# A change to a kernel

A Trainium2 kernel in raw Bass. Each change is traced through the code before it is run; then its result is given, and at the end why.

## The inputs

From the reference program:

~~~python
D_MODEL = 1024
BATCH = 1
SEQ = 1024
DEPTH = 1
MEM_LEN = 256
D_MIX = D_MODEL
D_SSD = D_MIX // 2
SSD_HEAD_DIM = 64
SSD_HEADS = D_SSD // SSD_HEAD_DIM
SSD_GROUPS = 2
SSD_STATE = 128
CONV_WIDTH = 4
CHUNK = 128
D_XBC = D_SSD + 2 * SSD_GROUPS * SSD_STATE
D_DIFF = D_MIX - D_SSD
DIFF_HEAD_DIM = 64
DIFF_HEADS = D_DIFF // (2 * DIFF_HEAD_DIM)
Q_BLOCK = 128
ROPE_THETA = 10000.0
D_IN = D_SSD + D_XBC + SSD_HEADS + 3 * D_DIFF
MEM_HEADS = 4
MEM_HEAD_DIM = D_MODEL // MEM_HEADS
D_FF = 4 * D_MODEL
NORM_EPS = 1e-6
kernel_name = "hybrid_ssd_diffattn_memxattn_sqrelu"
~~~

The reference program's inputs, by name, type and shape:

~~~text
x: float32 [1, 1024, 1024]
mem: float32 [1, 256, 1024]
positions: int32 [1, 1024]
norm_mix_pre: float32 [1, 1024]
norm_mix_post: float32 [1, 1024]
norm_mem_q: float32 [1, 1024]
norm_mem_kv: float32 [1, 1024]
norm_mem_post: float32 [1, 1024]
norm_mlp_pre: float32 [1, 1024]
norm_mlp_post: float32 [1, 1024]
w_in: float32 [1, 1024, 3080]
conv_w: float32 [1, 4, 1, 1024]
conv_b: float32 [1, 1024]
dt_bias: float32 [1, 8]
a_log: float32 [1, 8]
d_skip: float32 [1, 8]
ssd_norm_w: float32 [1, 512]
lambda_q1: float32 [1, 64]
lambda_k1: float32 [1, 64]
lambda_q2: float32 [1, 64]
lambda_k2: float32 [1, 64]
subln_w: float32 [1, 128]
w_out: float32 [1, 1024, 1024]
w_mq: float32 [1, 1024, 1024]
w_mk: float32 [1, 1024, 1024]
w_mv: float32 [1, 1024, 1024]
w_mo: float32 [1, 1024, 1024]
w_up: float32 [1, 1024, 4096]
w_down: float32 [1, 4096, 1024]
~~~

## The kernel

This version passes the check below. Parts that the changes do not touch are left out, as marked.

~~~python
import math
from contextlib import ExitStack
import concourse.bass as bass
import numpy as np
from concourse import mybir
F32 = mybir.dt.float32
F32R = mybir.dt.float32r
BF16 = mybir.dt.bfloat16
I32 = mybir.dt.int32
ALU = mybir.AluOpType
ACT = mybir.ActivationFunctionType
AX = mybir.AxisListType
P = 128
T = 1024
D = 1024
NT = T // P
KD = D // P
MEM = 256
MT = MEM // P
D_SSD = 512
XBC = 1024
SSD_H = 8
# ... lines 23 to 30 left out
UC = 256
# ... lines 32 to 40 left out
PROJ = [("xbc", 4, 4), ("dt", 2, 0), ("v", 8, 2), ("q", 8, 2), ("k", 8, 2), ("z", 8, 2),
        ("mk", 2, 4), ("mv", 2, 4), ("wo", 8, 4), ("mq", 4, 4), ("mo", 8, 4)]
def proj_tables():
    first, unit, steps, u = {}, {}, [], 0
    for name, per, n in PROJ:
        first[name], unit[name] = len(steps), u
        steps += [(name, s) for s in range(per * max(n, 1))]
        u += n
    return first, unit, steps, u
STEP0, UNIT0, STEPS, N_UNITS = proj_tables()
PER_UNIT = {name: per for name, per, _ in PROJ}
XBC_ORDER = [(0, 0), (1, 0), (0, 1), (1, 1)] + [(m, half) for m in range(2, KD) for half in range(2)]
XBC_CONV = {2: 0, 3: 1, **{2 * m + 1: m for m in range(2, KD)}}
OUT_ORDER = ([(u, i) for u in range(2) for i in range(NT)] + [(2, 0), (2, 1), (2, 2)]
             + [x for i in range(NT - 3) for x in ((3, i), (2, i + 3))] + [(3, i) for i in range(NT - 3, NT)])
# ... lines 56 to 67 stand in the diff
for _a, _b in (("wo", "q"), ("mo", "mlp")):
    for _t in range(NT + 2):
        POWS += [(_b, _t - 2)] * (_t >= 2) + [(_a, _t)] * (_t < NT)
        SQUARES += [(_a, _t)] * (_t < NT) + [(_b, _t - 1)] * (1 <= _t <= NT)
POWS += [("down", i) for i in range(NT)]
SQUARES += [("down", i) for i in range(NT)]
SQ = {what: n for n, what in enumerate(SQUARES)}
POW = {what: n for n, what in enumerate(POWS)}
COL = {}
for _what in POWS:
    COL[_what] = sum(DH if x[0] == "o" else 1 for x in COL)
N_COLS = len(POWS) + NT * (DH - 1)
def build(nc, t, out):
    ctx = ExitStack()
    with ctx:
# ... lines 83 to 101 left out
        oph = at("oph", "OPH", 0, [P, KD, T], F32R)
        opl = at("opl", "OPL", 0, [P, KD, T], F32R)
# ... lines 104 to 132 left out
        memh = at("memh", "TMP", 0, [P, KD, MEM], F32R)
        meml = at("meml", "MISC", 0, [P, KD, MEM], F32R)
        m_in = at("m_in", "OPL", 0, [P, 2, D])
        h_mem = at("h_mem", "OPL", 8192, [P, 2, D])
        m_junk = at("m_junk", "OPL", 16384, [P, D])
        kmt = at("kmt", "V", 0, [P, KD, MEM])
        vm = at("vm", "V", 8192, [P, MT, D])
# ... lines 140 to 143 left out
        mprobs_t = at("mprobs_t", "TMP", 8192, [P, 2, MH * MT, P])
# ... lines 145 to 152 left out
        dts = [at(f"dts{n}", "MISC", 3072 + 256 * n, [P, NT, SSD_H]) for n in range(9)]
        ncum = dts[3]
# ... lines 155 to 157 left out
        ident = small("ident", [P, P])
# ... lines 159 to 185 left out
        ps = ctx.enter_context(nc.psum_tensor("ps", [P, 8, 512], F32))
# ... lines 187 to 205 left out
        dt_v, dt_s = sem("dt_v"), sem("dt_s")
# ... lines 207 to 214 left out
        ex_done = [sem(f"ex_done{c}") for c in range(2)]
# ... lines 216 to 219 left out
        ms_done, mmx_done, mex_done, mn_done = sem("ms_done"), sem("mmx_done"), sem("mex_done"), sem("mn_done")
        mt_done, mt_ev, mo_done, mo_hi, mo_lo = (sem(n) for n in ("mt_done", "mt_ev", "mo_done", "mo_hi", "mo_lo"))
# ... lines 222 to 226 left out
        cols = {"xbc": (w_in, COL_XBC), "v": (w_in, COL_V), "q": (w_in, COL_Q), "k": (w_in, COL_K),
                "z": (w_in, COL_Z), "mk": (t["w_mk"][0], 0), "mv": (t["w_mv"][0], 0),
                "wo": (t["w_out"][0], 0), "mq": (t["w_mq"][0], 0), "mo": (t["w_mo"][0], 0)}
# ... lines 230 to 242 left out
        def split_at(name, s):
            if name in ("wo", "mo"):
# ... lines 245 to 253 left out
        def unit_end(u):
# ... lines 255 to 260 left out
            if name in ("wo", "mo"):
                return pj_done, STEP0[name] + OUT_UNIT_END[u - UNIT0[name]]
            return pj_done, STEP0[name] + (u - UNIT0[name] + 1) * PER_UNIT[name]
        BRANCH = {"wo": 0, "mo": 1, "down": 2}
# ... lines 265 to 272 left out
        def _(sp):
            def load_half(q, src):
                if q >= 2:
                    sp.wait_ge(w_lo, q - 1)
                sp.dma_start(raw[:, q % 2, :], src).then_inc(raw_loaded[q % 2], 16)
# ... lines 278 to 294 left out
            for name, _, units in PROJ:
                for u in range(units):
                    for half in range(2):
# ... lines 298 to 302 left out
                        src = unit_source(name, u, half)
                        load_half(q, src)
# ... lines 305 to 325 left out
        def _(pool):
            g = nc.gpsimd
            g.memset(ident[:], 0.0).then_inc(pool_c, 1)
            g.memset(mhalf[:], -0.5).then_inc(pool_c, 1)
            pool.wait_ge(pool_c, 2)
            g.affine_select(out=ident[:], in_=ident[:], compare_op=ALU.not_equal, fill=1.0, base=0,
# ... lines 332 to 352 left out
            def pow_step(what):
                w = 4 if what[0] == "o" else 1
                pool.wait_ge(ms_ready, POW[what] + 1)
                src, dst = pow_cols(what, w)
                g.tensor_tensor(dst, src, mhalf[:, 0:w], ALU.pow).then_inc(rms_ready, 1)
# ... lines 358 to 364 left out
            for what in POWS[4:]:
                kind, i = what
                if what == ("down", 0):
                    resid_ready(pool, "mo", POOL_TILES - 1)
                    resid_ready(pool, "mo", NT - 1)
                    g.memset(proj_out[:], 0.0).then_inc(acc_done, 4)
                if kind in ("wo", "mo") and 1 <= i <= POOL_TILES:
# ... lines 372 to 377 left out
        def _(act):
# ... lines 379 to 384 left out
            def slot_free(u):
                if u >= 2:
                    sem_of, n = unit_end(u - 2)
                    act.wait_ge(sem_of, n)
            def split_hi(q):
                act.wait_ge(raw_loaded[q % 2], 16 * (q // 2 + 1))
                slot_free(q // 2)
                s.activation(wh[:, (q // 2) % 2, (q % 2) * 1024:(q % 2 + 1) * 1024], raw[:, q % 2, :],
                             ACT.Copy).then_inc(w_hi, 1)
            def square(what, src, dst, scale=1.0):
                if SQ[what]:
                    act.wait_ge(sq_done, SQ[what])
                s.activation(dst, src, ACT.Square, scale=scale, accum_out=stat[:, COL[what]:COL[what] + 1]).then_inc(sq_done, 1)
# ... lines 398 to 404 stand in the diff
            act.dma_start(pos_i[0:NT, :], t["positions"][0].rearrange("(i p) -> i p", p=P)).then_inc(rows_loaded, 16)
            act.dma_start(conv_rows[0:4 * KD, :], t["conv_w"][0, :, 0].rearrange("w (m p) -> (w m) p", p=P)
                          ).then_inc(rows_loaded, 16)
            act.dma_start(conv_rows[4 * KD:5 * KD, :], t["conv_b"][0].rearrange("(m p) -> m p", p=P)
                          ).then_inc(rows_loaded, 16)
            def in_square(i):
                act.wait_ge(x_loaded[i % 4], 16 * (i // 4 + 1))
                square(("in", i), x_in[:, i % 4, :], junk[:])
            def in_hi(i):
                tr_hi(TR_IN + i, oph[:, :, i * P:(i + 1) * P])
            for i in range(4):
                in_square(i)
                if i >= 2:
# ... lines 418 to 456 left out
            for half in range(2):
                g = STEP0["dt"] + half
                act.wait_ge(pj_done, g + 1)
                s.activation(dt_rows[0:SSD_H, half * 512:(half + 1) * 512], ps[0:SSD_H, g % 3, :], ACT.Copy).then_inc(ev["dt"], 1)
            silu(6)
            silu(7)
            act.wait_ge(small_loaded, N_SMALL)
            act.wait_ge(dt_v, 1)
            after(s.activation(dts[1][:], dts[0][:], ACT.Abs))
            s.activation(dts[2][:], dts[1][:], ACT.Exp, scale=-1.0).then_inc(dt_s, 1)
            act.wait_ge(dt_v, 2)
            s.activation(dts[4][:], dts[3][:], ACT.Ln).then_inc(dt_s, 1)
# ... lines 469 to 478 stand in the diff
                    act.wait_ge(ssd_m, c)
                    act.wait_ge(ssd_b, c)
                s.activation(b_cb[:], ps[:, 5, :].rearrange("p (k c) -> p k c", k=4), ACT.Copy).then_inc(ssd_bcb, 1)
                both = ps[:, 6:8, :].rearrange("p b (h l) -> p (b h) l", h=4)
                for h in range(SSD_H):
                    ins = s.activation(decay[:, h, :], both[:, h, :], ACT.Exp, bias=ncum[:, c, h:h + 1])
                ins.then_inc(ssd_exp, 1)
            def rope_evac(st, name):
                dst, base_n = (qt, 0) if name == "q" else (kt, 16)
                u, i = st // NT, st % NT
                act.wait_ge(rt_done, base_n + st + 1)
                s.activation(dst[:, 2 * u:2 * u + 2, i * P:(i + 1) * P],
                             ps[:, 3, 0:UC].rearrange("p (k c) -> p k c", k=2), ACT.Copy,
                             scale=0.125 if name == "q" else 1.0).then_inc(rt_ev, 1)
            for n in range(Y_DONE + NT):
                name, st = STEPS[STEP0["v"] + n] if n < 64 else (None, 0)
                g = STEP0["v"] + n
                if name == "v":
                    u, i = st // NT, st % NT
                    act.wait_ge(pj_done, g + 1)
                    s.activation(vt[:, i, u * UC:(u + 1) * UC], ps[:, g % 3, 0:UC], ACT.Copy).then_inc(ev["v"], 1)
                if name == "z":
                    act.wait_ge(pj_done, g + 1)
                    if st >= 2:
                        act.wait_ge(gate_done, st - 1)
                    elif st == 0:
                        act.wait_ge(ssd_b, NT)
                    s.activation(silu_z[:, st % 2, :], ps[:, g % 3, 0:UC], ACT.Silu).then_inc(ev["z"], 1)
# ... lines 507 to 512 stand in the diff
                    rope_evac((n - 18) % 16, "q" if n - 2 < 32 else "k")
                if n >= Y_DONE:
                    i = n - Y_DONE
                    act.wait_ge(gate_done, NT + i + 1)
# ... lines 517 to 522 stand in the diff
                if n >= 2:
                    act.wait_ge(comb_done, n - 1) if c else act.wait_ge(pt_done, n - 1)
                src = ps[:, 2 * c:2 * c + 2, :].rearrange("p b k -> p (b k)")
                s.activation(probs[:, n % 2, c, 0:keys], src[:, 0:keys], ACT.Exp, bias=nmax[:, n % 2, c:c + 1],
                             accum_out=sums[:, n % 4, c:c + 1]).then_inc(ex_done[c], 1)
            act.wait_ge(pj_done, STEP0["z"] + 16)
            for i in range(MT):
                act.dma_start(m_in[:, i, :], t["mem"][0][i * P:(i + 1) * P, :]).then_inc(x_loaded[i], 16)
            act.wait_ge(ssd_b, NT)
            act.dma_start(gain_b[:], rows(t["norm_mem_kv"][0:1, :])).then_inc(gain_b_loaded, 16)
            act.dma_start(gain_a[:], rows(t["norm_mix_post"][0:1, :])).then_inc(gain_a_loaded, 16)
            for n in range(NS + 3):
                if n < NS:
                    attn_exp(n, 0)
                    attn_exp(n, 1)
                if n in (6, 7):
                    act.wait_ge(x_loaded[n - 6], 16 * 3)
                    square(("mem", n - 6), m_in[:, n - 6, :], m_junk[:])
                if n >= 1 and n - 1 < NS:
                    k = n - 1
                    i = steps[k][0]
                    act.wait_ge(pt_done, k + 1)
                    if k >= 2:
                        act.wait_ge(pv_done, k - 1)
# ... lines 547 to 552 stand in the diff
                    act.wait_ge(pv_done, k + 1)
                    o = ps[:, 6 + k % 2, 0:P]
                    s.activation(mix[:, 4 + h, i * P:(i + 1) * P], o, ACT.Copy, scale=recs[:, k % 4, 0:1])
                    if k >= 4:
                        act.wait_ge(o_ev, k - 3)
                    elif k == 0:
# ... lines 559 to 566 stand in the diff
                name, st = STEPS[STEP0["mk"] + n]
                g = STEP0["mk"] + n
                for q in split_at(name, st):
                    split_hi(q)
                act.wait_ge(pj_done, g + 1)
                dst = kmt[:, st, :] if name == "mk" else vm[:, st % MT, (st // MT) * UC:(st // MT + 1) * UC]
                s.activation(dst, ps[:, g % 3, 0:UC], ACT.Copy).then_inc(ev[name], 1)
                if n % 2:
                    i = n // 2
                    tr_hi(TR_MIX + i, oph[:, :, i * P:(i + 1) * P])
            for i in range(NT):
                act.dma_start(resid[:, i, :], t["x"][0][i * P:(i + 1) * P, :]).then_inc(resid_loaded, 16)
            def out_proj(name, nxt, tr0):
                def norm_hi(i):
                    tr_hi(tr0 + i, oph[:, :, i * P:(i + 1) * P])
                st = 0
                for k in range(NT + 1):
                    while k < NT and st <= OUT_COMPLETE[k]:
                        u, i = OUT_ORDER[st]
                        g = STEP0[name] + st
                        act.wait_ge(pj_done, g + 1)
                        s.activation(proj_out[:, i, u * UC:(u + 1) * UC], ps[:, g % 3, 0:UC], ACT.Copy).then_inc(ev[name], 1)
                        for q in split_at(name, st):
                            split_hi(q)
                        st += 1
                    if k < NT:
                        act.wait_ge(ev[name], st)
                        square((name, k), proj_out[:, k, :], junk[:])
                    if k >= 3:
                        norm_hi(k - 3)
                    if 1 <= k <= NT:
                        resid_ready(act, name, k - 1)
                        square((nxt, k - 1), resid[:, k - 1, :], junk[:])
                norm_hi(6)
                norm_hi(7)
            out_proj("wo", "q", TR_Q)
            act.wait_ge(h_ready, TR_Q + NT)
# ... lines 604 to 613 left out
            for n in range(NT + 2):
                if n < NT:
# ... lines 616 to 618 left out
                    src = ps[:, 2 * (n % 2):2 * (n % 2) + 2, :].rearrange("p b (h m) -> p (b h) m", h=2)
                    for h in range(MH):
                        ins = s.activation(mprobs[:, n % 2, h, :], src[:, h, :], ACT.Exp, bias=mmax[:, n % 2, h:h + 1],
                                           accum_out=msum[:, n % 2, h:h + 1])
                    ins.then_inc(mex_done, 1)
# ... lines 624 to 630 left out
                if n >= 2:
                    k = n - 2
                    act.wait_ge(mo_done, k + 1)
                    s.activation(oph[:, :, k * P:(k + 1) * P], ps[:, 6:8, :].rearrange("p b (h m) -> p (b h) m", h=4),
                                 ACT.Copy).then_inc(mo_hi, 1)
            out_proj("mo", "mlp", TR_MLP)
            act.wait_ge(h_ready, TR_MLP + NT)
            act.dma_start(gain_a[:], rows(t["norm_mlp_post"][0:1, :])).then_inc(gain_a_loaded, 16)
            def relu_sq(done, sq_free, st, par):
                f, half = st % 2, st // 2
                act.wait_ge(up_done, done)
# ... lines 642 to 644 left out
                act.wait_ge(relu_done, done)
# ... lines 646 to 673 left out
        def _(dve):
# ... lines 675 to 677 left out
                n_dv[0] += 1
                ins.then_inc(dv, 1)
                dve.wait_ge(dv, n_dv[0])
            def split_lo(q):
                dve.wait_ge(w_hi, q + 1)
                part = (slice(None), (q // 2) % 2, slice((q % 2) * 1024, (q % 2 + 1) * 1024))
                v.tensor_tensor(wl[part], raw[:, q % 2, :], wh[part].bitcast(F32), ALU.subtract).then_inc(w_lo, 1)
            def mean(what, n, w=1):
                c = stat[:, COL[what]:COL[what] + w]
                v.tensor_scalar(c, c, 1.0 / n, EPS, ALU.mult, ALU.add).then_inc(ms_ready, 1)
            def squares(what):
                dve.wait_ge(sq_done, SQ[what] + 1)
            def tr_lo(n, dst_h, dst_l):
# ... lines 691 to 697 stand in the diff
                v.scalar_tensor_tensor(dst, src, rms[:, COL[what]:COL[what] + 1], gain, ALU.mult, ALU.mult).then_inc(h_ready, 1)
            def in_mean(i):
                squares(("in", i))
                mean(("in", i), D)
            def in_norm(i):
                if i >= 2:
                    dve.wait_ge(tr_done, 2 * (i - 1))
                if i == 0:
                    dve.wait_ge(gain_b_loaded, 16)
                normalise(("in", i), i, x_in[:, i % 4, :], gain_b[:], h_in[:, i % 2, :])
            def in_lo(i):
                tr_lo(i, oph[:, :, i * P:(i + 1) * P], opl[:, :, i * P:(i + 1) * P])
            for i in range(4):
# ... lines 711 to 772 left out
            after(v.tensor_tensor(dts[0][:], ps[:, 3, 0:64].rearrange("p (c h) -> p c h", h=SSD_H),
                                  heads8[:, 0, :].unsqueeze(1).to_broadcast([P, NT, SSD_H]), ALU.add))
            v.tensor_scalar(dts[3][:], dts[0][:], 0.0, None, ALU.max).then_inc(dt_v, 1)
            dve.wait_ge(dt_s, 1)
            after(v.tensor_scalar(dts[5][:], dts[3][:], 0.0, None, ALU.add))
            after(v.tensor_scalar(dts[3][:], dts[2][:], 1.0, None, ALU.add))
            v.tensor_scalar(dts[6][:], dts[3][:], -1.0, None, ALU.add).then_inc(dt_v, 1)
            dve.wait_ge(dt_v, 2)
            after(v.tensor_scalar(dts[7][:], dts[6][:], 1e-30, None, ALU.max))
            after(v.reciprocal(dts[7][:], dts[7][:]))
            after(v.tensor_tensor(dts[7][:], dts[7][:], dts[2][:], ALU.mult))
            dve.wait_ge(dt_s, 3)
            after(v.tensor_tensor(dts[7][:], dts[7][:], dts[4][:], ALU.mult))
            after(v.scalar_tensor_tensor(dts[8][:], dts[6][:], 0.0, dts[2][:], ALU.is_equal, ALU.mult))
            after(v.tensor_tensor(dts[7][:], dts[7][:], dts[8][:], ALU.add))
            after(v.tensor_tensor(dts[0][:], dts[7][:], dts[5][:], ALU.add))
            v.scalar_tensor_tensor(dts[1][:], dts[0][:], -1.0,
# ... lines 790 to 792 left out
            cum, end = dts[5], dts[6]
# ... lines 794 to 798 left out
            v.tensor_tensor(dts[2][:], end[:], cum[:], ALU.subtract).then_inc(dt_v, 1)
            dve.wait_ge(dt_s, 7)
            after(v.tensor_tensor(lam[:, 4:5], lam[:, 3:4], lam[:, 2:3], ALU.subtract))
            after(v.tensor_scalar(lam[:, 4:5], lam[:, 4:5], -LAMBDA_INIT, None, ALU.add))
            dt, e_cum, e_end, dt_end = dts[0], dts[4], dts[7], dts[2]
            after(v.tensor_tensor(dt_end[:], dt[:], dts[8][:], ALU.mult))
# ... lines 805 to 836 left out
            def rope(st, name, g):
# ... lines 838 to 844 left out
                src = ps[:, g % 3, 0:UC].rearrange("p (a h c) -> p a h c", a=4, h=2)
                dst = roped[:, n % 2, :].rearrange("p (a h c) -> p a h c", a=4, h=2)
                tmp = rope_b[:].rearrange("p (a h c) -> p a h c", a=4, h=2)
                spread_t = lambda tab: tab[:, i, :].unsqueeze(1).to_broadcast([P, 4, HALF_DIM])
                for h in range(2):
                    v.tensor_tensor(dst[:, :, h, :], src[:, :, h, :], spread_t(cos_t), ALU.mult)
                if n:
                    dve.wait_ge(rope_done, n)
                v.tensor_tensor(tmp[:, :, 0, :], src[:, :, 1, :], spread_t(nsin_t), ALU.mult)
                v.tensor_tensor(tmp[:, :, 1, :], src[:, :, 0, :], spread_t(sin_t), ALU.mult).then_inc(ev[name], 1)
# ... lines 855 to 864 left out
            for n in range(64):
# ... lines 866 to 877 left out
                if n in SSD_FIRST:
                    ssd_first(SSD_FIRST[n])
# ... lines 880 to 888 left out
            NS = len(steps)
            def attn_max(n, c):
                keys = (steps[n][0] + 1) * P
                dve.wait_ge(s_done[c], n + 1)
                if n >= 2:
                    dve.wait_ge(ex_done[c], n - 1)
                src = ps[:, 2 * c:2 * c + 2, :].rearrange("p b k -> p (b k)")
                v.tensor_reduce(nmax[:, n % 2, c:c + 1], src[:, 0:keys], AX.X, ALU.max, negate=True).then_inc(mx_done[c], 1)
            def attn_comb(n):
                keys = (steps[n][0] + 1) * P
                dve.wait_ge(ex_done[0], n + 1)
                dve.wait_ge(ex_done[1], n + 1)
# ... lines 901 to 911 left out
                dve.wait_ge(rms_ready, POW[("o", i)] + 1)
                for h in range(DH):
                    o = mix[:, 4 + h, i * P:(i + 1) * P]
                    ins = v.scalar_tensor_tensor(o, o, rms[:, COL[("o", i)] + h:COL[("o", i)] + h + 1], sub_w[:], ALU.mult, ALU.mult)
                ins.then_inc(h_ready, 1)
            for n in range(NS + 7):
                if n < NS:
                    attn_max(n, 0)
                if 1 <= n <= NS:
                    attn_comb(n - 1)
                if n < NS:
                    attn_max(n, 1)
                if n < 3:
# ... lines 925 to 930 stand in the diff
                        mean(("mem", i), D)
                if n == 9:
                    dve.wait_ge(gain_b_loaded, 32)
                    for i in range(MT):
                        normalise(("mem", i), TR_MEM + i, m_in[:, i, :], gain_b[:], h_mem[:, i, :])
                if n >= 9 and (n - 9) % 4 == 0 and (n - 9) // 4 < NT:
# ... lines 937 to 944 stand in the diff
                    split_lo(q)
                if n % 2:
                    i = n // 2
                    tr_lo(TR_MIX + i, oph[:, :, i * P:(i + 1) * P], opl[:, :, i * P:(i + 1) * P])
            def scale_branch(name, i):
                dve.wait_ge(rms_ready, POW[(name, i)] + 1)
                v.scalar_tensor_tensor(proj_out[:, i, :], proj_out[:, i, :], rms[:, COL[(name, i)]:COL[(name, i)] + 1],
                                       gain_a[:], ALU.mult, ALU.mult).then_inc(scaled, 1)
                if i >= POOL_TILES:
                    dve.wait_ge(scaled, NT * BRANCH[name] + i + 1)
                    v.tensor_tensor(resid[:, i, :], resid[:, i, :], proj_out[:, i, :], ALU.add).then_inc(resid_v, 1)
            def out_proj(name, nxt, tr0):
                def norm(i):
                    if i >= 2:
                        dve.wait_ge(tr_done, 2 * (tr0 + i - 1))
                    resid_ready(dve, name, i)
                    normalise((nxt, i), tr0 + i, resid[:, i, :], gain_b[:], h_tok[:, i % 2, :])
                def norm_lo(i):
                    tr_lo(tr0 + i, oph[:, :, i * P:(i + 1) * P], opl[:, :, i * P:(i + 1) * P])
                st = 0
                for k in range(NT + 2):
                    if k >= 2:
                        squares((nxt, k - 2))
                        mean((nxt, k - 2), D)
                    if k == 1:
                        dve.wait_ge(gain_a_loaded, 48 if name == "wo" else 64)
                        dve.wait_ge(gain_b_loaded, 48 if name == "wo" else 64)
                        dve.wait_ge(resid_loaded, 16 * NT)
                    if 1 <= k <= NT:
                        scale_branch(name, k - 1)
                    if k >= 2:
                        norm(k - 2)
                    while k < NT and st <= OUT_COMPLETE[k]:
                        for q in split_at(name, st):
                            split_lo(q)
                        st += 1
                    if k < NT:
                        squares((name, k))
                        mean((name, k), D)
                    if k >= 3:
                        norm_lo(k - 3)
                norm_lo(7)
            out_proj("wo", "q", TR_Q)
# ... lines 988 to 990 left out
            for n in range(NT + 3):
                if n >= 3:
                    k = n - 3
                    dve.wait_ge(mo_hi, k + 1)
                    v.tensor_tensor(opl[:, :, k * P:(k + 1) * P], ps[:, 6:8, :].rearrange("p b (h m) -> p (b h) m", h=4),
                                    oph[:, :, k * P:(k + 1) * P].bitcast(F32), ALU.subtract).then_inc(mo_lo, 1)
                if n < NT:
                    dve.wait_ge(ms_done, n + 1)
                    if n >= 2:
                        dve.wait_ge(mex_done, n - 1)
                    src = ps[:, 2 * (n % 2):2 * (n % 2) + 2, :].rearrange("p b (h m) -> p (b h) m", h=2)
                    v.tensor_reduce(mmax[:, n % 2, :], src, AX.X, ALU.max, negate=True).then_inc(mmx_done, 1)
                if 1 <= n <= NT:
                    k = n - 1
                    dve.wait_ge(mex_done, k + 1)
# ... lines 1006 to 1008 left out
            out_proj("mo", "mlp", TR_MLP)
# ... lines 1010 to 1068 left out
        def _(pe):
            te = nc.tensor
            def three(o, lh, ll, rh, rl, first, last):
                te.matmul(o, lh, rh, start=first, stop=False)
                te.matmul(o, lh, rl, start=False, stop=False)
                return te.matmul(o, ll, rh, start=False, stop=last)
# ... lines 1075 to 1078 left out
            def token_step(name, st, lh, ll, tile, unit=None):
                g, u = STEP0[name] + st, UNIT0[name] + (st // PER_UNIT[name] if unit is None else unit)
                bank_free(pe, g)
                unit_ready(u)
                for k in range(KD):
                    ins = three(ps[:, g % 3, 0:UC], lh[:, k, tile * P:(tile + 1) * P], ll[:, k, tile * P:(tile + 1) * P],
                                wcols(wh, u % 2, k), wcols(wl, u % 2, k), k == 0, k == KD - 1)
                ins.then_inc(pj_done, 1)
            def feature_step(name, st, rh, rl, f, c0, n):
                per = PER_UNIT[name]
                g, u = STEP0[name] + st, UNIT0[name] + st // per
                bank_free(pe, g)
                unit_ready(u)
                for k in range(KD):
                    ins = three(ps[:, g % 3, 0:n], wcols(wh, u % 2, k, f * P, P), wcols(wl, u % 2, k, f * P, P),
                                rh[:, k, c0:c0 + n], rl[:, k, c0:c0 + n], k == 0, k == KD - 1)
                ins.then_inc(pj_done, 1)
            def transpose_tile(n, src):
                if n >= 2:
                    pe.wait_ge(lo_done, 2 * (n - 1))
# ... lines 1099 to 1105 stand in the diff
                transpose_tile(TR_IN + i, lambda k: h_in[:, i % 2, k * P:(k + 1) * P])
            in_tile(0)
            in_tile(1)
            pe.wait_ge(rows_loaded, 48)
            pe.wait_ge(pos_ready, 1)
            te.transpose(ps[:, 3, 0:5 * KD], conv_rows[0:5 * KD, :], ident[0:5 * KD, 0:5 * KD])
            te.transpose(ps[:, 3, 64:64 + NT], pos_rows[0:NT, :], ident[0:NT, 0:NT]).then_inc(rows_tr, 1)
            in_tile(2)
            in_tile(3)
            for st in range(16):
                f, half = XBC_ORDER[st]
# ... lines 1117 to 1125 stand in the diff
                bank_free(pe, g)
                for k in range(KD):
                    tok = slice(half * 512, (half + 1) * 512)
                    cols8 = slice(k * SSD_H, k * SSD_H + P)
                    ins = three(ps[:, g % 3, :], wdt_h[:, cols8], wdt_l[:, cols8], oph[:, k, tok], opl[:, k, tok],
                                k == 0, k == KD - 1)
                ins.then_inc(pj_done, 1)
            def dt_transpose():
                pe.wait_ge(ev["dt"], 2)
                for i in range(NT):
                    ins = te.transpose(ps[:, 3, i * SSD_H:(i + 1) * SSD_H], dt_rows[0:SSD_H, i * P:(i + 1) * P],
                                       ident[0:SSD_H, 0:SSD_H])
                ins.then_inc(dt_tr, 1)
            da = dts[1]
            def sums_of_da():
# ... lines 1141 to 1143 left out
                te.matmul(ps[:, 4, 0:64], tri[:], da_all, start=True, stop=True)
                te.matmul(ps[:, 4, 64:128], ones[:], da_all, start=True, stop=True).then_inc(cum_done, 1)
            def ssd_products(c):
                tok = slice(c * P, (c + 1) * P)
                pe.wait_ge(silu_done, KD)
                pe.wait_ge(dt_v, 3)
# ... lines 1150 to 1153 left out
                for k in range(4):
                    te.transpose(ps[:, 4, k * P:(k + 1) * P], mix[:, k, tok], ident[:])
                for gr in range(2):
                    te.transpose(ps[:, 5, gr * P:(gr + 1) * P], mix[:, 4 + gr, tok], ident[:])
                for gr in range(2):
                    te.matmul(ps[:, 5, (2 + gr) * P:(3 + gr) * P], mix[:, 4 + gr, tok], mix[:, 6 + gr, tok],
                              start=True, stop=True)
                for b in range(2):
                    te.matmul(ps[:, 6 + b, :], ident_b[:], mask_s[:].rearrange("p a l -> p (a l)"), start=True, stop=False)
                    for h in range(4):
                        hh = 4 * b + h
                        ins = te.matmul(ps[:, 6 + b, h * P:(h + 1) * P], da[:, c, hh:hh + 1].to_broadcast([P, P]), tri[:],
                                        start=False, stop=h == 3)
                ins.then_inc(ssd_a, 1)
            def ssd_outputs(c):
                pe.wait_ge(ssd_m, c + 1)
                pe.wait_ge(ssd_x, 3 * c + 3)
                for h in range(SSD_H):
                    te.matmul(ps[:, 4, h * 64:(h + 1) * 64], cb_decay[:, h, :], xdt[:, h * 64:(h + 1) * 64],
                              start=True, stop=True)
                for gr in range(2):
                    ins = te.matmul(ps[:, 6, gr * 256:(gr + 1) * 256], b_cb[:, gr, :], xdt_end[:, gr * 256:(gr + 1) * 256],
                                    start=True, stop=True)
                if c:
                    pe.wait_ge(ssd_h, c)
                    for gr in range(2):
                        ins = te.matmul(ps[:, 7, gr * 256:(gr + 1) * 256], mix[:, 6 + gr, c * P:(c + 1) * P],
                                        state[:, gr * 256:(gr + 1) * 256], start=True, stop=True)
                ins.then_inc(ssd_b, 1)
            def rope_transpose(n):
                pe.wait_ge(rope_done, n + 1)
                if n:
                    pe.wait_ge(rt_ev, n)
                for b in range(2):
                    ins = te.transpose(ps[:, 3, b * P:(b + 1) * P], roped[:, n % 2, b * P:(b + 1) * P], ident[:])
                ins.then_inc(rt_done, 1)
            for n in range(66):
                if n < 64:
                    name, st = STEPS[STEP0["v"] + n]
# ... lines 1193 to 1199 stand in the diff
                if n in SSD_LAST:
                    ssd_outputs(SSD_LAST[n])
                if 16 <= n - 2 < 48:
                    rope_transpose(n - 18)
            steps = [(i, h) for i in range(NT) for h in range(DH)]
            NS = len(steps)
            pe.wait_ge(ev["z"], 16)
            pe.wait_ge(rt_ev, 32)
            pe.wait_ge(ev["v"], 16)
            def scores(n, c):
                i, h = steps[n]
                half = slice(64 * c, 64 * c + 64)
                if n:
                    pe.wait_ge(ex_done[c], n)
                for k0 in range(0, (i + 1) * P, 512):
                    kn = min(512, (i + 1) * P - k0)
                    diag = k0 + kn == (i + 1) * P
                    ins = te.matmul(ps[:, 2 * c + k0 // 512, 0:kn], qt[half, h, i * P:(i + 1) * P], kt[half, h, k0:k0 + kn],
                                    start=True, stop=not diag)
# ... lines 1219 to 1228 stand in the diff
                    pe.wait_ge(pt_ev, k + 1)
                    if k >= 2:
                        pe.wait_ge(o_ev, k - 1)
                    for b in range(i + 1):
# ... lines 1233 to 1238 stand in the diff
                    pe.wait_ge(comb_done, k + 1)
                    if k:
                        pe.wait_ge(pt_ev, k)
                    for b in range(i + 1):
                        ins = te.transpose(ps[:, 4 + b // 4, (b % 4) * P:(b % 4 + 1) * P],
                                           probs[:, k % 2, 0, b * P:(b + 1) * P], ident[:])
# ... lines 1245 to 1252 stand in the diff
                if name == "mk":
                    feature_step("mk", st, memh, meml, st % 2, 0, MEM)
                else:
                    token_step("mv", st, memh, meml, st % MT)
                if n % 2:
                    i = n // 2
# ... lines 1259 to 1266 stand in the diff
                        norm_tile(tr0, OUT_TR[st])
            out_proj("wo", TR_Q, lambda st: pe.wait_ge(lo_done, 2 * (TR_MIX + st + 1)) if st < NT else None)
            for st in range(16):
                f, half = XBC_ORDER[st]
# ... lines 1271 to 1280 stand in the diff
                        pe.wait_ge(mex_done, n - 1)
                    for h in range(MH):
                        for d in range(2):
                            ins = te.matmul(ps[:, 2 * (n % 2) + h // 2, (h % 2) * MEM:(h % 2 + 1) * MEM],
# ... lines 1285 to 1290 stand in the diff
                    if k:
                        pe.wait_ge(mo_lo, k)
                    for d in range(KD):
                        for m in range(MT):
# ... lines 1295 to 1300 stand in the diff
                    if k:
                        pe.wait_ge(mt_ev, k)
                    for h in range(MH):
                        for m in range(MT):
                            b = h * MT + m
# ... lines 1306 to 1312 stand in the diff
                f, half = st % 2, st // 2
                for k in range(KD):
                    ins = three(ps[:, st, :], wcols(wh, slot, k, f * P, P), wcols(wl, slot, k, f * P, P),
                                oph[:, k, half * 512:(half + 1) * 512], opl[:, k, half * 512:(half + 1) * 512],
                                k == 0, k == KD - 1)
                ins.then_inc(up_done, 1)
            def down_step(n, par, slot, wait):
                i, ch = n // 2, n % 2
                pe.wait_ge(acc_done, wait)
                for f in range(2):
                    tok, col = slice(i * P, (i + 1) * P), slice(f * 1024 + ch * 512, f * 1024 + (ch + 1) * 512)
                    ins = three(ps[:, 4 + n % 4, :], uh[:, par, f, tok], ul[:, par, f, tok],
                                wh[:, slot, col], wl[:, slot, col], f == 0, f == 1)
                ins.then_inc(down_done, 1)
            unit_ready(N_UNITS)
            for st in range(4):
# ... lines 1329 to 1336 stand in the diff
                    for st in range(4):
                        pe.wait_ge(relu_done, jj * 8 + (4 * r + st + 1))
                        up_step(st, 1)
                    pe.wait_ge(w_lo, jj * 8 + 2 * (N_UNITS + 2 * r + 3))
                    pe.wait_ge(ul_done, jj * 8 + (4 * r + 4))
                    for n in range(16):
                        down_step(n, r, 0, jj * 32 + (16 * r + n + 1))
            unit_ready(N_UNITS + 2 * NJ - 3)
            for st in range(4):
                pe.wait_ge(relu_done, 4 * (NJ - 2) + st + 1)
                up_step(st, 1)
            for j, slot in ((NJ - 2, 0), (NJ - 1, 1)):
                unit_ready(N_UNITS + NJ + j)
# ... lines 1350 to 1372 left out
~~~

## The check

Each version is built for the chip and then run in the instruction-level simulator with its race detector on. The run must end, and the outputs must be finite and agree with the reference within bounds. A version can fail by a data race, a semaphore race, a deadlock, NaN or inf, wrong values, a read of memory that it has not written, or a refusal by the build. The simulator fills memory that was never written with NaN and refuses most reads of bytes that still belong to an earlier tile. The race detector takes semaphore waits and drains, with what follows from them, as order. Queue order serves between TensorE's matmuls and transposes, except in the row-tile case below; on another engine it does not order a compute instruction's write after an earlier compute instruction's read, whatever the distance. It also counts as data races, when nothing orders them, two engines on one PSUM bank and 32-partition quadrant, reads included; two matmuls from different row tiles of one tiling mode into one bank and quadrant; and two Pool instructions in which different Q7 cores both read or both write the same 16 partitions, the cores being counted from each operand's start partition. A wait on an engine's compute instruction covers its earlier compute instructions. Most reads of SBUF or PSUM bytes last written under another tensor's name are refused, padding included.

## Change 1, to the kernel above

~~~diff
--- before.py
+++ after.py
@@ -56,12 +56,14 @@
 OUT_COMPLETE = [OUT_ORDER.index((3, i)) for i in range(NT)]
 OUT_UNIT_END = [max(n for n, x in enumerate(OUT_ORDER) if x[0] == u) + 1 for u in range(4)]
 OUT_SPLIT = {0: 2, 4: 3, 8: 4, 12: 5, 16: 6, 17: 7, OUT_UNIT_END[2]: 8, OUT_UNIT_END[2] + 1: 9}
-OUT_TR = {OUT_COMPLETE[i + 2]: i for i in range(6)}
+OUT_TR = {OUT_COMPLETE[i + 2]: i for i in range(5)}
 Y_DONE = 57
-SSD_FIRST = {4 + 5 * c: c for c in range(NT)}
+SSD_FIRST = {5 + 5 * c: c for c in range(NT)}
 SSD_MID = {n + 1: c for n, c in SSD_FIRST.items()}
 SSD_LAST = {n + 3: c for n, c in SSD_FIRST.items()}
 TR_IN, TR_MEM, TR_MIX, TR_Q, TR_MLP = 0, 8, 10, 18, 26
+def tr_bank(n):
+    return 2 * (n - TR_MEM) if TR_MEM <= n < TR_MIX else 4 + 2 * (n % 2)
 POWS = ([("in", i) for i in range(NT)] + [("y", i) for i in range(NT)] + [("mem", i) for i in range(MT)]
         + [("o", i) for i in range(NT)])
 SQUARES = [x for x in POWS if x[0] != "o"]
@@ -398,7 +400,7 @@
             def tr_hi(n, dst):
                 for b in range(2):
                     act.wait_ge(tr_done, 2 * n + b + 1)
-                    s.activation(dst[:, 4 * b:4 * b + 4], ps[:, 4 + 2 * (n % 2) + b, :].rearrange("p (k c) -> p k c", k=4),
+                    s.activation(dst[:, 4 * b:4 * b + 4], ps[:, tr_bank(n) + b, :].rearrange("p (k c) -> p k c", k=4),
                                  ACT.Copy).then_inc(hi_done, 1)
             rows = lambda a: a.partition_broadcast(P)
             act.dma_start(gain_b[:], rows(t["norm_mix_pre"][0:1, :])).then_inc(gain_b_loaded, 16)
@@ -469,10 +471,11 @@
             s.activation(heads8[:, 1, :], heads8[:, 1, :], ACT.Exp).then_inc(dt_s, 1)
             act.wait_ge(lam_s, 1)
             s.activation(lam[:, 2:4], lam[:, 0:2], ACT.Exp).then_inc(dt_s, 1)
-            act.wait_ge(dt_v, 3)
-            s.activation(dts[4][:], dts[5][:], ACT.Exp).then_inc(dt_s, 1)
-            s.activation(dts[7][:], dts[6][:], ACT.Exp).then_inc(dt_s, 1)
-            s.activation(dts[8][:], dts[2][:], ACT.Exp).then_inc(dt_s, 1)
+            def decays():
+                act.wait_ge(dt_v, 3)
+                s.activation(dts[4][:], dts[5][:], ACT.Exp).then_inc(dt_s, 1)
+                s.activation(dts[7][:], dts[6][:], ACT.Exp).then_inc(dt_s, 1)
+                s.activation(dts[8][:], dts[2][:], ACT.Exp).then_inc(dt_s, 1)
             def ssd_act(c):
                 act.wait_ge(ssd_a, c + 1)
                 if c:
@@ -507,6 +510,8 @@
                 if name:
                     for q in split_at(name, st):
                         split_hi(q)
+                if n == 3:
+                    decays()
                 if n in SSD_FIRST:
                     ssd_act(SSD_FIRST[n])
                 if 16 <= n - 2 < 48:
@@ -517,6 +522,8 @@
                     square(("y", i), mix[:, 0:4, i * P:(i + 1) * P], junk[:, 0:512].rearrange("p (k c) -> p k c", k=4))
             steps = [(i, h) for i in range(NT) for h in range(DH)]
             NS = len(steps)
+            def mem_hi(i):
+                tr_hi(TR_MEM + i, memh[:, :, i * P:(i + 1) * P])
             def attn_exp(n, c):
                 keys = (steps[n][0] + 1) * P
                 act.wait_ge(mx_done[c], n + 1)
@@ -547,6 +554,9 @@
                     src = ps[:, 4:6, :].rearrange("p b k -> p (b k)")
                     s.activation(probs_t[:, k % 2, 0:i + 1, :].rearrange("p b k -> p (b k)"), src[:, 0:(i + 1) * P],
                                  ACT.Copy).then_inc(pt_ev, 1)
+                if n == NS + 1:
+                    mem_hi(0)
+                    mem_hi(1)
                 if n >= 2 and n - 2 < NS:
                     k = n - 2
                     i, h = steps[k]
@@ -559,8 +569,6 @@
                         act.wait_ge(sq_done, 2 * NT)
                     s.activation(junk[:, (k % 4) * P:(k % 4 + 1) * P], o, ACT.Square, scale=recs[:, k % 4, 0:1],
                                  accum_out=stat[:, COL[("o", i)] + h:COL[("o", i)] + h + 1]).then_inc(o_ev, 1)
-            for i in range(MT):
-                tr_hi(TR_MEM + i, memh[:, :, i * P:(i + 1) * P])
             act.wait_ge(h_ready, TR_MEM + MT)
             act.dma_start(gain_b[:], rows(t["norm_mem_q"][0:1, :])).then_inc(gain_b_loaded, 16)
             for n in range(16):
@@ -691,7 +699,7 @@
                 for b in range(2):
                     dve.wait_ge(hi_done, 2 * n + b + 1)
                     v.tensor_tensor(dst_l[:, 4 * b:4 * b + 4],
-                                    ps[:, 4 + 2 * (n % 2) + b, :].rearrange("p (k c) -> p k c", k=4),
+                                    ps[:, tr_bank(n) + b, :].rearrange("p (k c) -> p k c", k=4),
                                     dst_h[:, 4 * b:4 * b + 4].bitcast(F32), ALU.subtract).then_inc(lo_done, 1)
             def normalise(what, n, src, gain, dst):
                 dve.wait_ge(rms_ready, POW[what] + 1)
@@ -925,6 +933,9 @@
                     y_norm(5 + n)
                 if n < 2:
                     y_mean(6 + n)
+                if n == NS + 2:
+                    for i in range(MT):
+                        tr_lo(TR_MEM + i, memh[:, :, i * P:(i + 1) * P], meml[:, :, i * P:(i + 1) * P])
                 if n == 8:
                     for i in range(MT):
                         squares(("mem", i))
@@ -937,8 +948,6 @@
                     o_mean((n - 9) // 4)
                 if n >= 10 and (n - 10) % 4 == 0:
                     o_norm((n - 10) // 4)
-            for i in range(MT):
-                tr_lo(TR_MEM + i, memh[:, :, i * P:(i + 1) * P], meml[:, :, i * P:(i + 1) * P])
             for n in range(16):
                 name, st = STEPS[STEP0["mk"] + n]
                 for q in split_at(name, st):
@@ -1099,7 +1108,7 @@
                 pe.wait_ge(h_ready, n + 1)
                 for b in range(2):
                     for k in range(4):
-                        ins = te.transpose(ps[:, 4 + 2 * (n % 2) + b, k * P:(k + 1) * P], src(4 * b + k), ident[:])
+                        ins = te.transpose(ps[:, tr_bank(n) + b, k * P:(k + 1) * P], src(4 * b + k), ident[:])
                     ins.then_inc(tr_done, 1)
             pe.wait_ge(consts_ready, 1)
             def in_tile(i):
@@ -1117,9 +1126,11 @@
                 if st in (0, 2):
                     pe.wait_ge(lo_done, 4 * st + 8)
                 feature_step("xbc", st, oph, opl, f % 2, half * 512, 512)
-                if st < 2:
-                    in_tile(2 * st + 4)
-                    in_tile(2 * st + 5)
+                if st == 0:
+                    in_tile(4)
+                if st == 1:
+                    for i in range(5, NT):
+                        in_tile(i)
             pe.wait_ge(wdt_lo, 2)
             for half in range(2):
                 g = STEP0["dt"] + half
@@ -1193,7 +1204,7 @@
                     token_step(name, st, oph, opl, st % NT)
                 if n == 0:
                     dt_transpose()
-                if n == 2:
+                if n == 3:
                     sums_of_da()
                 if n in SSD_FIRST:
                     ssd_products(SSD_FIRST[n])
@@ -1219,10 +1230,16 @@
                     if diag:
                         ins = te.matmul(ps[:, 2 * c + k0 // 512, kn - P:kn], ident_b[:], mask_q[:], start=False, stop=True)
                 ins.then_inc(s_done[c], 1)
+            def mem_tile(i):
+                pe.wait_ge(ex_done[0], NS)
+                pe.wait_ge(ex_done[1], NS)
+                transpose_tile(TR_MEM + i, lambda k: h_mem[:, i, k * P:(k + 1) * P])
             for n in range(NS + 2):
                 if n < NS:
                     scores(n, 0)
                     scores(n, 1)
+                if n == NS + 1:
+                    mem_tile(1)
                 if n >= 2:
                     k = n - 2
                     i, h = steps[k]
@@ -1233,6 +1250,8 @@
                         ins = te.matmul(ps[:, 6 + k % 2, 0:P], probs_t[:, k % 2, b, :], vt[:, b, h * P:(h + 1) * P],
                                         start=b == 0, stop=b == i)
                     ins.then_inc(pv_done, 1)
+                if n == NS:
+                    mem_tile(0)
                 if 1 <= n <= NS:
                     k = n - 1
                     i = steps[k][0]
@@ -1245,8 +1264,6 @@
                     ins.then_inc(pt_done, 1)
             pe.wait_ge(pt_ev, NS)
             pe.wait_ge(o_ev, NS)
-            for i in range(MT):
-                transpose_tile(TR_MEM + i, lambda k: h_mem[:, i, k * P:(k + 1) * P])
             pe.wait_ge(lo_done, 2 * (TR_MEM + MT))
             for n in range(16):
                 name, st = STEPS[STEP0["mk"] + n]
@@ -1259,8 +1276,10 @@
                     transpose_tile(TR_MIX + i, lambda k: mix[:, k, i * P:(i + 1) * P])
             def norm_tile(tr0, i):
                 transpose_tile(tr0 + i, lambda k: h_tok[:, i % 2, k * P:(k + 1) * P])
-            def out_proj(name, tr0, ready):
+            def out_proj(name, tr0, ready, done=0):
                 for st, (u, i) in enumerate(OUT_ORDER):
+                    if st < done:
+                        continue
                     ready(st)
                     token_step(name, st, oph, opl, i, u)
                     if st in OUT_TR:
@@ -1271,10 +1290,16 @@
                 if st in (0, 2):
                     pe.wait_ge(lo_done, 2 * (TR_Q + 2 * st + 4))
                 feature_step("mq", st, oph, opl, f % 2, half * 512, 512)
-                if st < 2:
-                    norm_tile(TR_Q, 6 + st)
+                if st == 0:
+                    norm_tile(TR_Q, 5)
+                    norm_tile(TR_Q, 6)
+                if st == 1:
+                    norm_tile(TR_Q, 7)
             pe.wait_ge(ev["mq"], 16)
             pe.wait_ge(ev["mv"], 8)
+            def first_mo_step(st):
+                pe.wait_ge(mo_lo, st + 1)
+                token_step("mo", st, oph, opl, st, 0)
             for n in range(NT + 2):
                 if n < NT:
                     if n >= 2:
@@ -1285,6 +1310,8 @@
                                             qct[:, 2 * h + d, n * P:(n + 1) * P], kmt[:, 2 * h + d, :],
                                             start=d == 0, stop=d == 1)
                     ins.then_inc(ms_done, 1)
+                if n == NT + 1:
+                    first_mo_step(1)
                 if n >= 2:
                     k = n - 2
                     pe.wait_ge(mt_ev, k + 1)
@@ -1295,6 +1322,9 @@
                             ins = te.matmul(ps[:, 6 + d // 4, (d % 4) * P:(d % 4 + 1) * P], vm[:, m, d * P:(d + 1) * P],
                                             mprobs_t[:, k % 2, (d // 2) * MT + m, :], start=m == 0, stop=m == MT - 1)
                     ins.then_inc(mo_done, 1)
+                if n == NT:
+                    pe.wait_ge(mex_done, NT)
+                    first_mo_step(0)
                 if 1 <= n <= NT:
                     k = n - 1
                     pe.wait_ge(mn_done, k + 1)
@@ -1306,7 +1336,7 @@
                             ins = te.transpose(ps[:, 4 + b // 4, (b % 4) * P:(b % 4 + 1) * P],
                                                mprobs[:, k % 2, h, m * P:(m + 1) * P], ident[:])
                     ins.then_inc(mt_done, 1)
-            out_proj("mo", TR_MLP, lambda st: pe.wait_ge(mo_lo, st + 1) if st < NT else None)
+            out_proj("mo", TR_MLP, lambda st: pe.wait_ge(mo_lo, st + 1) if st < NT else None, done=2)
             pe.wait_ge(lo_done, 2 * (TR_MLP + 4))
             pe.wait_ge(ev["mo"], 4 * NT)
             def up_step(st, slot):
@@ -1329,8 +1359,11 @@
                 if st == 2:
                     pe.wait_ge(lo_done, 2 * (TR_MLP + NT))
                 up_step(st, 0)
-                if st < 2:
-                    norm_tile(TR_MLP, 6 + st)
+                if st == 0:
+                    norm_tile(TR_MLP, 5)
+                    norm_tile(TR_MLP, 6)
+                if st == 1:
+                    norm_tile(TR_MLP, 7)
             with pe.Fori(0, (NJ - 2) // 2) as jj:
                 for r in range(2):
                     pe.wait_ge(w_lo, jj * 8 + 2 * (N_UNITS + 2 * r + 2))
~~~

### Trace

1. Hunks, in order.
   - `OUT_TR` now has 5 entries. `SSD_FIRST` moves to 5+5c. `tr_bank` is new: tile 8 uses banks 0-1, tile 9 uses banks 2-3, the rest use 4+2*(n%2).
   - `tr_hi`, `tr_lo` and `transpose_tile` use `tr_bank`.
   - ACT: `decays` (dts 4, 7, 8; `dt_v`, `dt_s`) moves from before the loop to n == 3.
   - ACT `mem_hi` (memh, hi_done) moves to n == NS+1. DVE mem `tr_lo` (meml, lo_done) moves to n == NS+2. PE `mem_tile` moves to n == NS and n == NS+1.
   - PE input tiles: 4 after xbc step 0; 5, 6, 7 after step 1. `sums_of_da` (bank 4) moves from n == 2 to n == 3.
   - `norm_tile` 5 and 6 come after mq/up step 0, 7 after step 1.
   - `first_mo_step` 0 and 1 run inside the memory attention loop; `out_proj` gets `done=2`.

2. Bank function. All three users call `tr_bank(n)`, so PE, ACT and DVE agree. For n = 0..7 and n >= 10 the value equals the old formula.

3. Input tiles. Old order: step 0, 4, 5, step 1, 6, 7. New order: step 0, 4, step 1, 5, 6, 7, step 2. Does step 1 wait on something that needs tile 5? It uses weight unit 0 (`st // per` = 0), already ready for step 0, and bank 1, outside the transposes' banks 4-7. It reads tokens 0..511, tiles 0-3, covered by `lo_done` >= 8. Step 2 waits for lo_done 16, with all eight tiles issued by then. This closes.

4. dt chain, first trips. DVE blocks at `dve.wait_ge(dt_s, 7)` before its 64-trip loop. `dt_s` 5..7 come from `decays`, which waits for `dt_v` 3, which needs the sums from PE at n = 3. Is there a cycle? PE v step 3 reuses the bank of v step 0, so it needs ACT's evacuation of v0. ACT does v0..v3 before `decays`, so that evacuation comes. If `decays` had stayed ahead of the loop, this would have locked; the two moves go together.

5. ACT also runs `split_hi` in trips 0..3. xbc fills units 0-3, v is units 4-5, so the next unit is 5, halves 10 and 11 (the body of `split_at` is left out, but only two weight slots exist). The loads wait for `w_lo` >= 9 and >= 10. PE v step 0 already needs unit 4, which is w_lo 10. Neither waits on a DVE split inside the blocked loop. Slot reuse waits for the end of unit 3, an xbc unit. No cycle.

6. Does an early `vt` write lose an order that `dt_v` 3 gave? ACT still waits for `dt_v` 2 before the loop. That covers all DVE work up to dts[6], and through it PE up to `dt_transpose`. Newly uncovered are PE's v steps 1 and 2 (which read oph, opl, wh and wl), the later DVE dts operations and `sums_of_da`; the printed ones of the last two use dts (MISC) and small tensors, and vt does not displace any of those. `dt_end` overwrites dts[2] after dt_s 7, after ACT's read. Closed on the printed lines.

7. SSD shift. Firsts are 5, 10, ..., 40; lasts are 8, ..., 43. ACT uses n = 5 for `ssd_act(0)`, after decays at 3; PE n = 5 waits for `dt_v` 3 before overwriting bank 4. The last outputs at 43 precede z at 48, where ACT waits for `ssd_b` NT. Rope uses bank 3 only. Every engine takes the same table.

8. Memory tiles on PE. NS = 32. At n = 32: PV of 30, then `mem_tile(0)` waits for both `ex_done` at 32, `lo_done` >= 14 and `h_ready` >= 9. ACT issues exp 31 in its trip 31 without needing PE trip 32. Banks 0-1 last held scores of step 31, channel 0; DVE's max precedes the exp through `mx_done`. `attn_comb` has hidden lines, but scores(n+1) overwrites on `ex_done` alone, so these banks are dead there. At n = 33 tile 1 takes banks 2-3, with lo_done >= 16 and h_ready >= 10; both normalisations ran at DVE n = 9, before any `o_norm`.

9. ACT trip 32 waits for `pt_done` 32, which PE issues after tile 0. Trip 33 does `mem_hi(0)`, `mem_hi(1)`, waiting for tr_done 17..20, then o of 31. PE trip 33 issues tile 1, then PV 31, needing `pt_ev` 32 (ACT trip 32) and `o_ev` 30 (k = 29). DVE trip 33 is `o_mean(6)`, needing o results up to step 27; trip 34 does tr_lo, then `o_norm(6)`. No cycle. Each tr_lo half waits for its hi_done, so ACT and DVE are not together in one bank.

10. Does memh (TMP 0..8191) or meml (MISC 0..8191) overwrite something PV 31 still reads? PV 31 reads `probs_t` slot 1 and `vt`, and is not finished when mem_hi starts. `vt` is the V projection, whose region name is not printed. The placement of `probs` and `probs_t` is left out. `probs` would be safe anywhere: its last PE read is covered by pt_done 32 on ACT and then by hi_done on DVE. `probs_t` under TMP 0 or MISC 0 would race; no printed line places it there. This stays as residual risk.

11. After the loop, PE waits for `pt_ev` NS, `o_ev` NS and `lo_done` 20. Banks 0-2 are then free for mk steps, banks 4-7 for the mix tiles. Mix tile 10 waits for lo_done 18, already met.

12. wo/mq. `norm_tile(5)` now follows mq step 0. That step needs lo of tiles 0-3 (DVE k = 6), banks of wo 29..31 (ACT k = 7), and the mq unit split at `OUT_UNIT_END[2]` and +1, also by k = 7. ACT's first wait on tile 5 is norm_hi(5) at k = 8. DVE's norm(6) at k = 8 waits for tile 4, issued after `OUT_COMPLETE[6]`; norm_lo(5) follows. norm(7) at k = 9 needs tile 5. Tile 6 waits for lo of tile 4, tile 7 for lo of tile 5. mq steps 0-2 need no mq evacuation, so ACT being still in `out_proj` does no harm. The mlp copy is the same with banks 0-3 for up steps, after `ev["mo"]` 32; tiles use 4-7.

13. `first_mo_step`. STEP0["mo"] = 16+2+64+16+32+16 = 146, so step 0 uses bank 2 and step 1 bank 0. At n = 8 PE waits for `mex_done` 8: scores 7 (banks 2-3) and 6 (banks 0-1) are consumed. `bank_free` for 146..148 concerns mq steps 13..15, covered by `ev["mq"]` 16. The loop's own matmuls and transposes now use 4-7 only.

14. Data: step 0 reads oph/opl tile 0 after `mo_lo` 1, step 1 tile 1 after 2. Both come from DVE trips 3 and 4. mex_done 8 comes from ACT trip 7, without PE trip 8. The mo unit 0 split belongs to the mq phase, since `OUT_SPLIT` starts at half 2. `OUT_ORDER[0]`, `[1]` are (0,0), (0,1), matching unit 0 and tile st. `done=2` skips just those; the smallest OUT_TR key is larger, so no norm tile is lost. ACT evacuates them after its loop, having waited for mo_done 8, so an alias of proj_out with kmt, vm or mprobs is covered.

15. Weighing. No printed line gives a cycle, a bank shared without a wait, or a miscount. The riskiest new access is mem_hi/tr_lo writing memh and meml before PV 31; the banks close by `pe.wait_ge(ex_done[1], NS)`, and the hidden placement of `probs_t` and `vt` stays open. The forecast is a pass, with a data race as the remaining danger.

Verdict before the run: it passes the check (chance of passing: 82 in 100).

### Result

The version passed the check.

## Why change 1 passed

A near version deadlocked:

~~~text
DeadlockException: Deadlock detected!
simulate(): machine quiescent with 28 timeline(s) still parked — deadlock:
  core 0 I-187: parked on SemWait { wait: SyncWait { sync_type: semaphore, id: 114, ant_name: Some("w_lo"), wait_mode: sem_ge_imm, wait_value: Some(11), wait_reg: None }, receive_overhead_ns: 0 }
  core 0 I-2521: parked on SemWait { wait: SyncWait { sync_type: semaphore, id: 149, ant_name: Some("cum_done"), wait_mode: sem_ge_imm, wait_value: Some(1), wait_reg: None }, receive_overhead_ns: 7 }
[cut]
~~~

From that version to this one:

~~~diff
--- before.py
+++ after.py
@@ -472,8 +472,9 @@
             act.wait_ge(lam_s, 1)
             s.activation(lam[:, 2:4], lam[:, 0:2], ACT.Exp).then_inc(dt_s, 1)
-            act.wait_ge(dt_v, 3)
-            s.activation(dts[4][:], dts[5][:], ACT.Exp).then_inc(dt_s, 1)
-            s.activation(dts[7][:], dts[6][:], ACT.Exp).then_inc(dt_s, 1)
-            s.activation(dts[8][:], dts[2][:], ACT.Exp).then_inc(dt_s, 1)
+            def decays():
+                act.wait_ge(dt_v, 3)
+                s.activation(dts[4][:], dts[5][:], ACT.Exp).then_inc(dt_s, 1)
+                s.activation(dts[7][:], dts[6][:], ACT.Exp).then_inc(dt_s, 1)
+                s.activation(dts[8][:], dts[2][:], ACT.Exp).then_inc(dt_s, 1)
             def ssd_act(c):
                 act.wait_ge(ssd_a, c + 1)
@@ -510,4 +511,6 @@
                     for q in split_at(name, st):
                         split_hi(q)
+                if n == 3:
+                    decays()
                 if n in SSD_FIRST:
                     ssd_act(SSD_FIRST[n])
~~~

The fragile place is the dt chain. Change 1 moves PE's `sums_of_da()` to `n == 3`, after v step 3. Step 3 has g = 21, bank 0, the same bank as v step 0 (g = 18), so it needs ACT's evacuation of step 0. The body of `bank_free` is not printed, but its call precedes the matmuls.

In the near version ACT stops before its loop at `act.wait_ge(dt_v, 3)`. DVE raises `dt_v` to 3 only after the sums, PE gives the sums only after v step 3, and that step waits for ACT. The message fits this ring. It shows a wait for `cum_done` 1, which `sums_of_da` supplies. It also shows `w_lo` 11, which is `sp.wait_ge(w_lo, q - 1)` for half 12, likely a follow-on stall. The PE and ACT entries are likely in the cut part.

Here `decays()` runs at `if n == 3:`, after ACT has evacuated v0 to v3, so PE reaches the sums, DVE raises `dt_v` to 3, and ACT gives `dt_s` 5 to 7. `ssd_act(0)` follows at n = 5. The rule, from the code, is that a wait must not stand ahead of the evacuation on which its own producer depends.

The early memory tiles hold too: `pe.wait_ge(ex_done[1], NS)` frees banks 0 to 3, and the pass covers the unprinted buffer placement.

On a chip. No chip run of this version is shown, and a pass in the simulator leaves that open.

The trace in hindsight. Step 4 decided it and named the very lock that the near version's run shows. Step 7 has one false remark: "Rope uses bank 3 only". PE's `rope_transpose` and ACT's `rope_evac` use bank 3, but DVE's rope reads `ps[:, g % 3, 0:UC]`, banks 0 to 2. That is harmless, since the SSD work uses banks 4 to 7. Step 12 overstates what mq step 0 needs: it has g = 130, bank 1, last used by wo step 29, which ACT evacuates at k = 5. Only mq steps 0 to 2 together need wo 29 to 31, the last of them at k = 7. That does not change the conclusion. These printed counts recount correctly: STEP0["mo"] = 146, tr_done 17..20, lo_done 14 and 16.

Steps 5, 6, 8 and 10 rested partly on left-out lines: the body of `split_at`, the hidden dts operations, the rest of `attn_comb`, and where `probs_t` and `vt` lie. The pass settles the doubt of steps 10 and 15 for the simulator: writing memh and meml before PV 31 raised no race.

To carry over. When a producer on one engine is moved later among steps that rotate through PSUM banks, check that each engine waiting for it first makes its own evacuations of the banks that the producer's engine must reuse on the way; here the sums after v step 3 needed the v0 evacuation ahead of the `dt_v` 3 wait.
